# A change to a kernel

A Trainium2 kernel in raw Bass. Each change is traced through the code before it is run; then its result is given, and at the end why.

## The inputs

From the reference program:

~~~python
D_MODEL = 1024
BATCH = 1
SEQ = 512
DEPTH = 1
DA_HEADS = 8
DA_HEAD_DIM = 64
DA_V_DIM = 2 * DA_HEAD_DIM
DA_QK_WIDTH = DA_HEADS * 2 * DA_HEAD_DIM
DA_V_WIDTH = DA_HEADS * DA_V_DIM
DA_Q_BLOCK = 128
SSD_D_INNER = 2 * D_MODEL
SSD_HEAD_DIM = 64
SSD_HEADS = SSD_D_INNER // SSD_HEAD_DIM
SSD_GROUPS = 4
SSD_HEADS_PER_GROUP = SSD_HEADS // SSD_GROUPS
SSD_D_STATE = 128
SSD_BC_WIDTH = SSD_GROUPS * SSD_D_STATE
SSD_XBC_WIDTH = SSD_D_INNER + 2 * SSD_BC_WIDTH
SSD_CONV = 4
SSD_CHUNK = 256
DT_MIN = 0.001
DT_MAX = 0.1
N_BRANCHES = 2
IN_SPLITS = (DA_QK_WIDTH, DA_QK_WIDTH, DA_V_WIDTH, SSD_D_INNER, SSD_XBC_WIDTH, SSD_HEADS, N_BRANCHES * D_MODEL)
IN_WIDTH = sum(IN_SPLITS)
PEER_N_KEYS = 128
PEER_N_EXPERTS = PEER_N_KEYS * PEER_N_KEYS
PEER_HEADS = 8
PEER_TOPK = 16
PEER_QUERY_DIM = 256
PEER_HALF_DIM = PEER_QUERY_DIM // 2
PEER_TOKEN_BLOCK = 512
ALPHA = (2 * DEPTH) ** 0.25
BETA = (8 * DEPTH) ** -0.25
EPS = 1e-5
DEPTH_2 = 2
CHUNK = 64
N_MIXERS = 2
NEG = -1e30
def setup_inputs(seed=0):
    out = dict(first_inputs(seed))
    for name, value in second_inputs(seed + 1).items():
        if name != "x":
            out[name + "_2"] = value
    return out
def setup_inputs(seed=0):
    import zlib
    import numpy as np
    out = dict(_drawn_inputs(seed))
    spreads = {}
    factors = {'b_ada': 5.397,
     'conv_b': 8.0,
     'd_skip': 8.0,
     'ssd_norm_w': 6.539,
     'lambda_q1': 5.484,
     'lambda_k1': 8.0,
     'lambda_q2': 8.0,
     'lambda_k2': 8.0,
     'da_subln_w': 7.525,
     'rw_w2_2': 8.0,
     'rw_a0_2': 8.0,
     'rw_k_k_2': 8.0,
     'rw_k_a_2': 8.0,
     'rw_gn_w_2': 8.0,
     'rw_gn_b_2': 23.952,
     'ml_conv_b_2': 8.0,
     'ml_b_i_2': 64.0,
     'ml_hn_w_2': 8.0}
    for name, (base, spread) in spreads.items():
        noise = np.random.default_rng([zlib.crc32(name.encode()), seed]).standard_normal(out[name].shape)
        drawn = base * np.exp(spread * noise) if base else spread * noise
        out[name] = jnp.asarray(drawn.astype(out[name].dtype))
    for name, factor in factors.items():
        out[name] = (out[name] * factor).astype(out[name].dtype)
    return out
~~~

## The kernel

This version passes the check below. Parts that the changes do not touch are left out, as marked.

~~~python
from contextlib import ExitStack
import numpy as np
import concourse.bass as bass
from concourse import mybir
ALU = mybir.AluOpType
ACT = mybir.ActivationFunctionType
AX_X = mybir.AxisListType.X
F32 = mybir.dt.float32
F32R = mybir.dt.float32r
I32 = mybir.dt.int32
U32 = mybir.dt.uint32
P = 128
S = 512
D = 1024
KT = D // P
TB = S // P
# ... lines 17 to 41 left out
class Chain:
    def __init__(self, eng, sem):
        self.eng, self.sem, self.n = eng, sem, 0
    def restart(self):
        self.eng.sem_clear(self.sem)
        self.n = 0
    def __call__(self, ins):
        ins.then_inc(self.sem, 1)
        self.n += 1
        self.eng.wait_ge(self.sem, self.n)
class Phase:
# ... lines 53 to 57 left out
    def sb(self, name, shape, dt=F32):
        return self.ctx.enter_context(self.nc.sbuf_tensor(f"{self.name}_{name}", shape, dt))
    def ps(self, name, shape, dt=F32):
        return self.ctx.enter_context(self.nc.psum_tensor(f"{self.name}_{name}", shape, dt))
    def sem(self, name):
        s = self.ctx.enter_context(self.nc.semaphore(f"{self.name}_{name}"))
        self.sems.append(s)
        return s
# ... lines 66 to 74 left out
        last = nc.tensor.matmul(out, w[:, k], x[:, k], start=(k == 0), stop=(k == n - 1))
# ... lines 76 to 80 left out
        last = nc.tensor.matmul(out, w[1][:, k], x[0][:, k], start=False, stop=(k == n - 1))
    return last
def w_tile(dram, t, n=1):
    return dram[ds(t, n)].rearrange("a p k n -> (a p) k n")
def tile_at(buf, t):
    return buf[:, ds(t, 1)].rearrange("p a n -> p (a n)")
def setup_phase(nc, io, C):
    with Phase(nc, "setup") as ph:
        loaded, made, chain_s, v_s = ph.sem("loaded"), ph.sem("made"), ph.sem("chain"), ph.sem("vchain")
# ... lines 90 to 98 left out
        ps = ph.ps("ps", [P, 2])
        lsum = ph.sem("lsum")
        with ph.block() as block:
# ... lines 102 to 155 left out
            def _(pe):
                pe.wait_ge(made, 1)
                pe.wait_ge(lsum, 1)
                nc.tensor.matmul(ps[:], C.ones[:], lamp[:], start=True, stop=True).then_inc(lsum, 1)
            @block.scalar
            def _(act):
                act.wait_ge(lsum, 2)
                nc.scalar.activation(lame[:], ps[:], ACT.Exp).then_inc(act_s, 1)
                act.wait_ge(loaded, 32)
                nc.scalar.activation(C.csil[:, 0:16], C.v("c", 0, 16), ACT.Silu)
ADA_CHUNK, ADA_CHUNKS, ADA_FIRST = 512, 36, 4
def ada_sums(nc, link, part, w, csil, weighted):
    link(nc.vector.tensor_scalar(part, w[:, 0], csil[:, 0:1], None, ALU.mult))
    for k in range(1, KT):
# ... lines 170 to 173 left out
        else:
            ins.then_inc(weighted, 1)
HALF = ADA_CHUNK // 2
def ada_half(io, first, h):
    return io["w_ada"][first + h // 2][:, :, h % 2 * HALF:(h % 2 + 1) * HALF]
def ada_half_sums(nc, link, acc, part, w, csil, weighted):
    link(nc.vector.tensor_scalar(acc, w[:, 0], csil[:, 0:1], None, ALU.mult))
    for k in range(1, KT):
        ins = nc.vector.scalar_tensor_tensor(out=acc if k < KT - 1 else part, in0=w[:, k], scalar=csil[:, k:k + 1],
                                             in1=acc, op0=ALU.mult, op1=ALU.add)
        if k < KT - 1:
            link(ins)
        else:
            ins.then_inc(weighted, 1)
def ada_columns(nc, out, part, C):
# ... lines 189 to 194 stand in the diff
        weighted, summed, kept, chain_s = ph.sem("weighted"), ph.sem("summed"), ph.sem("kept"), ph.sem("chain")
        bias_s = ph.sem("biased")
        w = ph.sb("w", [P, ADA_FIRST, KT, ADA_CHUNK])
        part = ph.sb("part", [P, ADA_FIRST, ADA_CHUNK])
        acc = ph.ps("acc", [P, ADA_FIRST, 512])
        with ph.block() as block:
            @block.sync
            def _(sp):
                for c in range(ADA_FIRST):
                    sp.dma_start(w[:, c], w_tile(io["w_ada"], c)).then_inc(loaded[c], 16)
            @block.vector
            def _(dve):
                link = Chain(dve, chain_s)
                for c in range(ADA_FIRST):
                    dve.wait_ge(loaded[c], 16)
                    ada_sums(nc, link, part[:, c], w[:, c], C.csil[:, 0:8], weighted)
                dve.wait_ge(kept, ADA_FIRST)
                nc.vector.tensor_tensor(C.mod[:, 0:16], C.mod[:, 0:16], C.v("b_ada", 0, 16), ALU.add
                                        ).then_inc(bias_s, 1)
# ... lines 214 to 216 left out
            def _(pe):
                for c in range(ADA_FIRST):
                    pe.wait_ge(weighted, c + 1)
# ... lines 220 to 222 left out
                    last.then_inc(summed, 1)
            @block.scalar
            def _(act):
                for c in range(ADA_FIRST):
                    act.wait_ge(summed, c + 1)
                    nc.scalar.activation(C.mod[:, 4 * c:4 * c + 4], acc[:, c, 0:4], ACT.Copy).then_inc(kept, 1)
def norm_phase(nc, C, name, src, dst, groups, size, count, eps, weight=None, bias=None, center=False, mod=None,
               times=None):
    with Phase(nc, name) as ph:
        squared, summed, sqrt_in, rooted = (ph.sem(n) for n in ("squared", "summed", "sqrt_in", "rooted"))
        centered, averaged, chain_s = ph.sem("centered"), ph.sem("averaged"), ph.sem("chain")
        RING = 4
# ... lines 235 to 238 left out
        acc = ph.ps("acc", [P, 2, S])
        avg = ph.ps("avg", [P, S])
        tiles = groups * size
        with ph.block() as block:
# ... lines 243 to 270 left out
            def _(dve):
# ... lines 272 to 278 left out
                def spread(g):
                    dve.wait_ge(rooted, g + 1)
                    link(nc.vector.reciprocal(inv[:, g % 2], var[:, g % 2]))
                    for t in range(g * size, g * size + size):
# ... lines 283 to 292 left out
                        if mod is not None:
                            layer, part = mod
# ... lines 295 to 333 left out
def mixing_gates(i):
    counts = [1, 2, 1, 2, 1, 2, 1, 1, 5]
    first = sum(counts[:i])
# ... lines 337 to 393 left out
def branches_phase(nc, io, C):
# ... lines 395 to 400 left out
    with Phase(nc, "br") as ph:
        loaded = [ph.sem(f"loaded{r}") for r in range(2)]
# ... lines 403 to 412 left out
        chain_s = ph.sem("chain")
# ... lines 414 to 430 left out
        mx, nb, sums, rec = (ph.sb(n, [P, 8]) for n in ("mx", "nb", "sums", "rec"))
# ... lines 432 to 438 left out
        ea, at = flat[:, 0:20 * P], flat[:, 20 * P:30 * P]
# ... lines 440 to 453 left out
        with ph.block() as block:
# ... lines 455 to 678 left out
            def _(act):
# ... lines 680 to 734 left out
                def keep_turn(p, qb):
                    keep(f"t{qb}", p, at[:, qb * (qb + 1) // 2 * P:(qb + 1) * (qb + 2) // 2 * P],
                         part=slice(0, (qb + 1) * P))
# ... lines 738 to 833 left out
            def _(dve):
# ... lines 835 to 866 left out
                def conv(kind, n):
# ... lines 868 to 871 left out
                    col = n if kind == "x" else 16 + n + 4 * (kind == "C")
# ... lines 873 to 881 left out
                def weights(t):
                    g = t // 4
                    for h in range(2):
                        dve.wait_ge(exp_done, 2 * t + h + 1)
                        for sb in range(TB):
                            part = e[:, 2 * (t % 2) + h, cb_slice(sb)]
# ... lines 888 to 973 left out
def decay_weights(nc, dve, e, rows, col):
    for sb in range(TB):
        last = nc.vector.tensor_scalar(e[:, cb_slice(sb)], rows[:, sb * P:S], col(sb), 0.0, ALU.subtract, ALU.min)
# ... lines 977 to 990 stand in the diff
        return range(MIX_ADA * (t - 1) // LAST_ADA, MIX_ADA * t // LAST_ADA)
    def number(kind, i):
        return {"a": 0, "s": KT, "y": 2 * KT}[kind] + i
    with Phase(nc, "mix") as ph:
        loaded = [ph.sem(f"loaded{r}") for r in range(2)]
        stage_loaded = [ph.sem(f"stage_loaded{r}") for r in range(STAGE)]
        gate_loaded = [ph.sem(f"gate_loaded{r}") for r in range(2)]
        ada_loaded = [ph.sem(f"ada_loaded{r}") for r in range(RING)]
        (x_high, x_low, w_high, w_low, projected, kept, opened, mixed, m_high, m_low, weighted, summed, mod_ready,
         chain_s) = (ph.sem(n) for n in ("x_high", "x_low", "w_high", "w_low", "projected", "kept", "opened", "mixed",
                                         "m_high", "m_low", "weighted", "summed", "mod_ready", "chain"))
# ... lines 1002 to 1005 left out
        gate = ph.sb("gate", [P, 2, S])
        aw = ph.sb("aw", [P, RING, KT, HALF])
# ... lines 1008 to 1020 stand in the diff
                def load_source(b):
                    if b >= STAGE:
                        sp.wait_ge(x_low, b - STAGE + 1)
# ... lines 1024 to 1028 left out
                def load_ada(h):
                    if h >= RING:
                        sp.wait_ge(weighted, h - RING + 1)
                    sp.dma_start(aw[:, h % RING], ada_half(io, ADA_FIRST, h)).then_inc(ada_loaded[h % RING], 16)
                for t, (kind, i, half) in enumerate(W):
# ... lines 1034 to 1037 left out
                    sp.dma_start(wf[:, t % 2], src[:, KT * half:KT * half + KT]).then_inc(loaded[t % 2], 16)
# ... lines 1039 to 1050 left out
                    for h in halves_of(t - 1):
                        load_ada(h)
# ... lines 1053 to 1056 left out
                    nc.gpsimd.tensor_tensor(wl[:, t % SLOTS], wf[:, t % 2], wh[:, t % SLOTS], ALU.subtract
                                            ).then_inc(w_low, 1)
            @block.tensor
# ... lines 1060 to 1066 stand in the diff
                        pe.wait_ge(kept, r - BANKS + 1)
                    pe.wait_ge(w_low, t + 1)
                    first = {"a": 0, "s": KT + KT * half, "y": 0}[kind]
                    out, slot, parts = of(kind, i), t % SLOTS, 2 if kind == "s" else 1
                    for k in range(KT):
                        if i == 0 and kind != "y":
                            pe.wait_ge(x_low, first + k + 1)
                        if t == T - KT:
                            pe.wait_ge(m_low, k + 1)
                        at = first + k
                        nc.tensor.matmul(out, wh[:, slot, k], xh[:, at], start=(half == 0 and k == 0), stop=False)
                        nc.tensor.matmul(out, wh[:, slot, k], xl[:, at], start=False, stop=False)
                        last = nc.tensor.matmul(out, wl[:, slot, k], xh[:, at], start=False,
                                                stop=(half == parts - 1 and k == KT - 1))
                    last.then_inc(projected, 1)
# ... lines 1082 to 1084 left out
            def _(act):
                def w_highs(t):
                    if t >= T:
                        return
                    act.wait_ge(loaded[t % 2], 16 * (t // 2 + 1))
                    if t >= SLOTS:
                        act.wait_ge(projected, t - SLOTS + 1)
# ... lines 1092 to 1121 left out
            def _(dve):
                link = Chain(dve, chain_s)
                def source_low(b):
                    dve.wait_ge(x_high, b + 1)
                    nc.vector.tensor_tensor(xl[:, b], stage[:, b % STAGE], xh[:, b], ALU.subtract).then_inc(x_low, 1)
                def sums(h):
# ... lines 1128 to 1144 stand in the diff
                        return
                    r = number(kind, i)
                    dve.wait_ge(projected, t + 1)
# ... lines 1148 to 1150 left out
                    elif kind == "s":
# ... lines 1152 to 1154 left out
                        dve.sem_inc(kept, 1)
                        nc.vector.tensor_tensor(mix[:, i], mix[:, i], stage[:, i % STAGE], ALU.add).then_inc(mixed, 1)
                    else:
                        x = C.X[:, i]
                        link(nc.vector.tensor_scalar(stage[:, i % STAGE], of(kind, i), C.m(0, 2, i), None, ALU.mult))
                        dve.sem_inc(kept, 1)
# ... lines 1161 to 1167 left out
                for t in range(T + 1):
                    if t < SSD_TILES // 2:
                        source_low(KT + 2 * t)
                        source_low(KT + 2 * t + 1)
                    if t > KT and t % 2 == 1 and (t - 11) // 2 in range(KT - 1):
                        mixed_low((t - 11) // 2)
# ... lines 1174 to 1185 stand in the diff
        loaded = [ph.sem(f"loaded{r}") for r in range(SLOTS)]
        x_high, x_low, w_high, w_low, projected, kept, chain_s = (ph.sem(n) for n in (
            "x_high", "x_low", "w_high", "w_low", "projected", "kept", "chain"))
        if halves is None:
# ... lines 1190 to 1195 left out
        acc = ph.ps("acc", [P, SLOTS, S])
        COL = 48 * layer + 8 * part
        with ph.block() as block:
            @block.sync
            def _(sp):
                with sp.Fori(0, KT // SLOTS) as i:
                    for r in range(SLOTS):
                        sp.wait_ge(w_low, SLOTS * i + r + 1)
                        sp.dma_start(wf[:, r], w_tile(weights, SLOTS * i + r)).then_inc(loaded[r], 16)
            @block.gpsimd
            def _(pool):
                pool.sem_inc(w_low, SLOTS)
# ... lines 1208 to 1212 left out
            def _(act):
                def w_highs(i, r):
                    act.wait_ge(loaded[r], 16 * (i + 1))
                    act.wait_ge(projected, SLOTS * i + r + 1)
# ... lines 1217 to 1264 left out
HEADS_PEER, TOPK = 8, 16
# ... lines 1266 to 1278 left out
GROUP = 4
# ... lines 1280 to 1284 left out
def peer_phase(nc, io, C):
# ... lines 1286 to 1290 left out
    with Phase(nc, "peer") as ph:
        keys_loaded = ph.sem("keys_loaded")
        loaded = [ph.sem(f"loaded{r}") for r in range(2)]
# ... lines 1294 to 1296 left out
        gate_loaded = [ph.sem(f"gate_loaded{r}") for r in range(2)]
        names = ("x_high", "x_low", "w_high", "w_low", "projected", "evicted", "scored", "score_kept", "selected",
                 "exp_in", "exp_out", "turned", "sel_kept", "rows_ready", "crossed", "gates_kept", "weighted",
# ... lines 1300 to 1306 stand in the diff
        aout = ph.sb("aout", [P, 2, S])
        keys = ph.sb("keys", [P, 2, P])
        q = C.H[:, 0:2]
        s = C.H[:, 2:4].rearrange("p j (b n) -> p j b n", n=P)
        pairs = C.H[:, 4:6].rearrange("p j (b x y) -> p (j b) x y", x=TOPK, y=TOPK)
# ... lines 1312 to 1323 left out
        first, second = ph.sb("first", [P, 2 * GROUP, P]), ph.sb("second", [P, 2 * GROUP, P])
# ... lines 1325 to 1327 left out
               for r in range(2)]
        ain = words[:, 4096:4096 + A_RING * S].rearrange("p (r n) -> p r n", n=S)
# ... lines 1330 to 1335 stand in the diff
        turn_banks = [sc[:, 0], sc[:, 1], banks[:, 6].rearrange("p (b n) -> p b n", n=P)]
        with ph.block() as block:
            @block.sync
            def _(sp):
                sp.dma_start(keys[:], io["keys"]).then_inc(keys_loaded, 16)
                def load(t):
# ... lines 1342 to 1345 left out
                    else:
                        query, expert = peer_tile(t)
                        src = w_tile(io["w_query"], query) if expert is None else w_tile(io["u"], expert)
                    sp.dma_start(wf[:, t % 2], src).then_inc(loaded[t % 2], 16)
# ... lines 1350 to 1357 left out
                def load_weights(e):
                    if e % 4 == 0:
                        g = e // 4
                        if g >= 2:
                            sp.wait_ge(weighted, 4 * (g - 1))
                        sp.dma_start(gin[g % 2], io["gates"][:, :, 4 * g:4 * g + 4].rearrange("b p i t -> p b (i t)")
                                     ).then_inc(gate_loaded[g % 2], 16)
                    if e >= A_RING:
                        sp.wait_ge(weighted, e - A_RING + 1)
# ... lines 1367 to 1384 left out
                for e in range(P):
                    if e + A_RING - 1 < P:
# ... lines 1387 to 1392 stand in the diff
                    pool.wait_ge(w_high, t + 1)
                    nc.gpsimd.tensor_tensor(wl[:, t % SLOTS], wf[:, t % 2], wh[:, t % SLOTS], ALU.subtract
                                            ).then_inc(w_low, 1)
            @block.scalar
            def _(act):
                act.sem_inc(evicted, BANKS)
                act.sem_inc(score_kept, 1)
                act.sem_inc(gates_kept, 2)
                def w_highs(t):
                    act.wait_ge(loaded[t % 2], 16 * (t // 2 + 1))
                    if t >= SLOTS:
                        act.wait_ge(projected, t - SLOTS + 1)
                    nc.scalar.activation(wh[:, t % SLOTS], wf[:, t % 2], ACT.Copy).then_inc(w_high, 1)
                def evict(t):
                    query, e = peer_tile(t)
                    act.wait_ge(projected, t + 1)
                    if e is None:
                        if query < 2:
                            act.wait_ge(x_low, KT)
                        else:
                            act.wait_ge(scored, 2 * (query // 2))
                        nc.scalar.activation(q[:, query % 2], acc[:, t % BANKS], ACT.Copy).then_inc(evicted, 1)
                    else:
                        if e >= 2:
                            act.wait_ge(act_stored[e % 2], 16 * (e // 2))
                        nc.scalar.activation(aout[:, e % 2], acc[:, t % BANKS], ACT.Gelu).then_inc(evicted, 1)
# ... lines 1419 to 1464 left out
            def _(pe):
# ... lines 1466 to 1493 left out
                def add_values(e, slot, begin=False, end=False):
# ... lines 1495 to 1503 left out
                    last.then_inc(projected, 1)
# ... lines 1505 to 1522 left out
                with pe.Fori(0, (SCORE_TILES - GATE_AT - GATE_TILES) // SLOTS) as i:
# ... lines 1524 to 1529 left out
                with pe.Fori(1, P // SLOTS - 1) as i:
                    for m in range(SLOTS):
# ... lines 1532 to 1537 stand in the diff
                    dve.wait_ge(x_high, k + 1)
                    nc.vector.tensor_tensor(xl[:, k], C.H[:, k], xh[:, k], ALU.subtract).then_inc(x_low, 1)
                dve.sem_inc(crossed, 2)
                dve.wait_ge(x_low, KT)
                link = Chain(dve, chain_s)
                grid = [P, TB, TOPK, TOPK]
                with dve.Fori(0, HEADS_PEER) as i:
# ... lines 1545 to 1560 left out
                    at = ds(i * TOPK, TOPK)
# ... lines 1562 to 1586 left out
                def weights(e):
# ... lines 1588 to 1592 left out
                    nc.vector.tensor_tensor(wts[:, e % 2].rearrange(split, t=GATE_BLOCK),
                                            ain[:, e % A_RING].rearrange(split, t=GATE_BLOCK),
                                            gin[e // 4 % 2][:, :, e % 4], ALU.mult).then_inc(weighted, 1)
                weights(0)
                for e in range(P):
                    if e + 1 < P:
                        weights(e + 1)
# ... lines 1600 to 1613 stand in the diff
CHUNK = 64
CHUNKS = S // CHUNK
DECAY = -float(np.exp(-0.5))
SCRATCH = {"logits": (2 * KT, P, S), "cum": (SSD_HEADS, S), "branches": (KT + SSD_TILES, P, S), "stabilisers": (2, 8, S), "gates": (S // 32, P, P, 32),
           "acts": (P, P, S)}
def swiglu_phases(nc, io, C, layer):
    with ExitStack() as ctx:
        hid_h = ctx.enter_context(nc.sbuf_tensor(f"hid_h{layer}", [P, FF_TILES, S], F32R))
        hid_l = ctx.enter_context(nc.sbuf_tensor(f"hid_l{layer}", [P, FF_TILES, S], F32R))
        with Phase(nc, f"up{layer}") as ph:
            BANKS, SLOTS = 4, 2
            loaded = [ph.sem(f"loaded{r}") for r in range(SLOTS)]
            (x_high, x_low, w_high, w_low, projected, silu_done, made, kept, hid_high) = (ph.sem(n) for n in (
                "x_high", "x_low", "w_high", "w_low", "projected", "silu_done", "made", "kept", "hid_high"))
# ... lines 1628 to 1641 stand in the diff
                @block.gpsimd
                def _(pool):
                    pool.sem_inc(w_low, SLOTS)
                    with pool.Fori(0, ROUNDS) as i:
                        for b in range(BANKS):
                            pool.wait_ge(w_high, BANKS * i + b + 1)
                            nc.gpsimd.tensor_tensor(wl[:, b % SLOTS], wf[:, b % SLOTS], wh[:, b % SLOTS], ALU.subtract
                                                    ).then_inc(w_low, 1)
# ... lines 1650 to 1658 stand in the diff
                                if b == 0:
                                    pe.wait_ge(x_low, k + 1)
                                nc.tensor.matmul(acc[:, b], wh[:, s, k], xh[:, k], start=(k == 0), stop=False)
                                nc.tensor.matmul(acc[:, b], wh[:, s, k], xl[:, k], start=False, stop=False)
                                last = nc.tensor.matmul(acc[:, b], wl[:, s, k], xh[:, k], start=False,
                                                        stop=(k == KT - 1))
                            last.then_inc(projected, 1)
                @block.scalar
                def _(act):
                    act.sem_inc(silu_done, 2)
                    def w_highs(i, b):
                        s = b % SLOTS
                        act.wait_ge(loaded[s], 32 * i + 16 * (b // SLOTS + 1))
                        act.wait_ge(projected, BANKS * i + b + 1)
                        nc.scalar.activation(wh[:, s], wf[:, s], ACT.Copy).then_inc(w_high, 1)
                    def silu(i, n):
                        act.wait_ge(projected, BANKS * i + 2 * n + 1 + SLOTS)
                        act.wait_ge(made, 2 * i + n + 1)
                        nc.scalar.activation(act_sb[:, n], acc[:, 2 * n], ACT.Silu).then_inc(silu_done, 1)
# ... lines 1678 to 1691 left out
                    for b in range(SLOTS):
                        w_highs(0, b)
                        for k in range(4 * b, 4 * b + 4):
                            nc.scalar.activation(xh[:, k], C.H[:, k], ACT.Copy).then_inc(x_high, 1)
                    with act.Fori(0, ROUNDS - 1) as i:
                        turn(i, True)
                    turn(ROUNDS - 1, False)
                @block.vector
                def _(dve):
                    dve.sem_inc(made, 2)
                    dve.sem_inc(kept, 2)
# ... lines 1703 to 1709 stand in the diff
                            dve.wait_ge(kept, 2 * i + n + 1)
                            nc.vector.tensor_tensor(prod[:, n], act_sb[:, n], acc[:, 2 * n + 1], ALU.mult
                                                    ).then_inc(made, 1)
# ... lines 1713 to 1721 stand in the diff
        small_loaded, mixed, projected, kept, small_done, part_done, diff_s = (ph.sem(n) for n in (
            "small_loaded", "mixed", "projected", "kept", "small_done", "part_done", "diff"))
        w = ph.sb("w", [P, 2, KT, P])
# ... lines 1725 to 1736 stand in the diff
        with ph.block() as block:
# ... lines 1738 to 1756 stand in the diff
                    nc.vector.tensor_tensor(diff[:, k, 1:S], C.H[:, k, 0:S - 1], C.H[:, k, 1:S], ALU.subtract)
# ... lines 1758 to 1776 stand in the diff
                        last = nc.vector.scalar_tensor_tensor(out=xs[:, n % 2, k], in0=diff[:, k],
# ... lines 1778 to 1796 stand in the diff
                        for r in range(2):
                            pe.wait_ge(loaded[r], 16 * (i + 1))
                            pe.wait_ge(kept, 2 * i + r + 1)
# ... lines 1800 to 1807 stand in the diff
                    product(nc, sacc[0:cols[1] - cols[0], n], ws[:, :, cols[0]:cols[1]], xs[:, (n + 3) % 2], KT
                            ).then_inc(small_done, 1)
                    if n < 2:
# ... lines 1811 to 1817 stand in the diff
                with act.Fori(0, 12) as i:
                    for r in range(2):
                        act.wait_ge(projected, 2 * i + r + 3)
                        nc.scalar.activation(tile_at(rkv, 2 * i + r), acc[:, r], ACT.Copy).then_inc(kept, 1)
# ... lines 1822 to 1856 left out
def rwkv_heads_phase(nc, io, C, rkv, wl, al, gl, gl2):
# ... lines 1858 to 1860 left out
    with Phase(nc, "rw") as ph:
# ... lines 1862 to 1867 left out
        chain_s = ph.sem("chain")
# ... lines 1869 to 1901 left out
        with ph.block() as block:
# ... lines 1903 to 1907 left out
            def _(pe):
# ... lines 1909 to 1945 left out
                def spread(name, j, rows):
                    out = begin(name, j)
                    for b in range(TB):
                        at = slice(b * P, (b + 1) * P)
# ... lines 1950 to 1953 left out
                def chain(j, c):
# ... lines 1955 to 2193 left out
            def _(dve):
# ... lines 2195 to 2240 left out
                def next_state(j, c):
                    dve.wait_ge(chained, 6 * j + c)
                    at = slice(c * CHUNK, (c + 1) * CHUNK)
# ... lines 2244 to 2370 left out
def mlstm_phase(nc, io, C):
# ... lines 2372 to 2376 left out
    SCORE_AT = [(0, 0, S), (1, 0, 384), (2, 0, 256), (1, 384, P)]
    with Phase(nc, "ml") as ph:
        loaded = [ph.sem(f"loaded{r}") for r in range(2)]
# ... lines 2380 to 2386 left out
        chain_s = ph.sem("chain")
# ... lines 2388 to 2407 left out
        def source(kind, n):
            first = {"q": 0, "k": 4, "v": 8, "g": 16}
# ... lines 2410 to 2412 left out
        with ph.block() as block:
# ... lines 2414 to 2437 left out
            def _(pe):
# ... lines 2439 to 2470 left out
                def scores(h):
# ... lines 2472 to 2475 left out
                    for sb in (0, 1, 3, 2):
                        n, at, width = SCORE_AT[sb]
# ... lines 2478 to 2683 left out
            def _(dve):
# ... lines 2685 to 2703 left out
                def weights(h):
                    dve.wait_ge(exp_done, h + 1)
                    parts = [e[:, buf(h), cb_slice(sb)] for sb in range(TB)]
# ... lines 2707 to 2710 left out
                    def weigh(sb):
                        n, at, width = SCORE_AT[sb]
# ... lines 2713 to 2801 left out
        def sb(name, shape):
            return ctx.enter_context(nc.sbuf_tensor(name, shape, F32))
# ... lines 2804 to 2815 left out
class Consts:
    def __init__(self, nc, ctx):
        def sb(name, shape, dt=F32):
            return ctx.enter_context(nc.sbuf_tensor(name, shape, dt))
        self.X, self.H = sb("X", [P, KT, S]), sb("H", [P, KT, S])
        self.vec = sb("vec", [P, VEC_COLS])
        self.mod = sb("mod", [P, 144])
        self.csil = sb("csil", [P, 16])
        self.ones, self.ones_bd, self.ident = sb("ones", [P, P]), sb("ones_bd", [P, P]), sb("ident", [P, P])
# ... lines 2825 to 2829 left out
    def v(self, name, k=0, n=1):
        return self.vec[:, ds(VEC_AT[name] + k, n)]
    def m(self, layer, part, k):
        col = 48 * layer + 8 * part + k
# ... lines 2834 to 2836 left out
        C = Consts(nc, ctx)
# ... lines 2838 to 2849 left out
def columns(v):
    return np.asarray(v).reshape(-1, P).T
def layouts(i):
# ... lines 2853 to 2857 left out
        "w_ada": np.concatenate([tiles(w, 512) for w in (i["w_ada"][0], i["ada_w_2"][0], i["ada_w_2"][1])]),
# ... lines 2859 to 2872 left out
    parts = {
# ... lines 2874 to 2900 left out
        "w_rw": tiles(big),
# ... lines 2902 to 2917 left out
    io = {k: nc.dram_tensor(f"in_{k}", a.shape, mybir.dt.from_np(a.dtype), kind="ExternalInput").ap()
          for k, a in arrays.items()}
    io["out"] = nc.dram_tensor("out_x", (P, KT, S), F32, kind="ExternalOutput").ap()
    for name, shape in SCRATCH.items():
        io[name] = nc.dram_tensor(name, shape, F32).ap()
# ... lines 2923 to 2926 left out
~~~

## The check

Each version is built for the chip and then run in the instruction-level simulator with its race detector on. The run must end, and the outputs must be finite and agree with the reference within bounds. A version can fail by a data race, a semaphore race, a deadlock, NaN or inf, wrong values, a read of memory that it has not written, or a refusal by the build. The simulator fills memory that was never written with NaN and refuses most reads of bytes that still belong to an earlier tile. The race detector takes semaphore waits and drains, with what follows from them, as order. Queue order serves between TensorE's matmuls and transposes, except in the row-tile case below; on another engine it does not order a compute instruction's write after an earlier compute instruction's read, whatever the distance. It also counts as data races, when nothing orders them, two engines on one PSUM bank and 32-partition quadrant, reads included; two matmuls from different row tiles of one tiling mode into one bank and quadrant; and two Pool instructions in which different Q7 cores both read or both write the same 16 partitions, the cores being counted from each operand's start partition. A wait on an engine's compute instruction covers its earlier compute instructions. Most reads of SBUF or PSUM bytes last written under another tensor's name are refused, padding included.

## Change 1, to the kernel above

~~~diff
--- before.py
+++ after.py
@@ -189,6 +189,21 @@
     for n in range(HALF // P):
         last = nc.tensor.matmul(out[:, n:n + 1], part[:, n * P:(n + 1) * P], C.ones[:, 0:1], start=True, stop=True)
     return last
+PIECES = 24
+def ada_piece(io, layer, n):
+    c, h = divmod(n, 2)
+    return io["w_ada"][12 * layer + c][:, 4 * h:4 * h + 4]
+def ada_step(nc, acc, out, w, csil, k):
+    if k == 0:
+        return nc.vector.tensor_scalar(acc, w, csil[:, 0:1], None, ALU.mult)
+    return nc.vector.scalar_tensor_tensor(out=out if k == KT - 1 else acc, in0=w, scalar=csil[:, k:k + 1], in1=acc,
+                                          op0=ALU.mult, op1=ALU.add)
+def add_bias(nc, C, link, layer, sums):
+    at = 48 * layer
+    link(nc.vector.tensor_tensor(C.mod[:, at:at + 48], sums, C.v("b_ada", at, 48), ALU.add))
+    for part_n in (1, 4):
+        col = at + 8 * part_n
+        link(nc.vector.tensor_scalar(C.mod[:, col:col + 8], C.mod[:, col:col + 8], 1.0, None, ALU.add))
 def ada_phase(nc, io, C):
     with Phase(nc, "ada") as ph:
         loaded = [ph.sem(f"loaded{r}") for r in range(ADA_FIRST)]
@@ -977,14 +992,13 @@
     return last
 MIX_TILES = [("a", i, 0) for i in range(KT)] + [("s", i, h) for i in range(KT) for h in range(2)] + [
     ("y", i, 0) for i in range(KT)]
-MIX_ADA = 40
+MIX_ADA = 16
 def mix_phase(nc, io, C):
     W = MIX_TILES
     T = len(W)
     BANKS, SLOTS, STAGE, RING = 5, 2, 4, 3
     SOURCES = KT + SSD_TILES
-    LAST_ADA = 28
-    OF_LAYER0 = 16
+    LAST_ADA = 20
     def halves_of(t):
         if not 1 <= t <= LAST_ADA:
             return range(0)
@@ -1008,13 +1022,10 @@
         part = ph.sb("part", [P, 2, HALF])
         bank = ph.ps("bank", [P, BANKS, S])
         asum = ph.ps("asum", [P, 2, HALF])
-        mods = ph.ps("mods", [P, 2, 512])
+        mods = ph.ps("mods", [P, 2 * MIX_ADA])
         mix = C.H
         def of(kind, i):
             return bank[:, number(kind, i) % BANKS]
-        def columns_of(h):
-            layer = h >= OF_LAYER0
-            return mods[:, int(layer), 2 * (h - OF_LAYER0 * layer):2 * (h - OF_LAYER0 * layer) + 2]
         with ph.block() as block:
             @block.sync
             def _(sp):
@@ -1060,7 +1071,7 @@
             def _(pe):
                 def columns(h):
                     pe.wait_ge(weighted, h + 1)
-                    ada_columns(nc, columns_of(h), part[:, h % 2], C).then_inc(summed, 1)
+                    ada_columns(nc, mods[:, 2 * h:2 * h + 2], part[:, h % 2], C).then_inc(summed, 1)
                 for t, (kind, i, half) in enumerate(W):
                     r = number(kind, i)
                     if half == 0 and r >= BANKS:
@@ -1128,17 +1139,11 @@
                     dve.wait_ge(ada_loaded[h % RING], 16 * (h // RING + 1))
                     if h >= 2:
                         dve.wait_ge(summed, h - 1)
-                    csil = C.csil[:, 0:8] if h < OF_LAYER0 else C.csil[:, 8:16]
-                    ada_half_sums(nc, link, asum[:, h % 2], part[:, h % 2], aw[:, h % RING], csil, weighted)
-                def finish(layer):
-                    dve.wait_ge(summed, MIX_ADA if layer else OF_LAYER0)
-                    at, end = (48, 96) if layer else (16, 48)
-                    link(nc.vector.tensor_tensor(C.mod[:, at:end], mods[:, layer, 0:end - at], C.v("b_ada", at, end - at),
-                                                 ALU.add))
-                    for part_n in (1, 4):
-                        col = 48 * layer + 8 * part_n
-                        if layer or part_n == 4:
-                            link(nc.vector.tensor_scalar(C.mod[:, col:col + 8], C.mod[:, col:col + 8], 1.0, None, ALU.add))
+                    ada_half_sums(nc, link, asum[:, h % 2], part[:, h % 2], aw[:, h % RING], C.csil[:, 0:8], weighted)
+                def finish():
+                    dve.wait_ge(summed, MIX_ADA)
+                    link(nc.vector.tensor_tensor(C.mod[:, 16:48], mods[:], C.v("b_ada", 16, 32), ALU.add))
+                    link(nc.vector.tensor_scalar(C.mod[:, 32:40], C.mod[:, 32:40], 1.0, None, ALU.add))
                 def take(t):
                     kind, i, half = W[t]
                     if kind == "s" and half == 0:
@@ -1174,12 +1179,11 @@
                     if t == T - KT:
                         take(t - 1)
                         mixed_low(KT - 1)
-                        finish(0)
+                        finish()
                     for h in halves_of(t):
                         sums(h)
                     if t >= 1 and t != T - KT:
                         take(t - 1)
-                finish(1)
 def split_residual_phase(nc, C, name, weights, kt, layer, part, alpha, src=None, halves=None):
     SLOTS = 2
     with Phase(nc, name) as ph:
@@ -1300,7 +1304,10 @@
                  "wt_high", "wt_low")
         (x_high, x_low, w_high, w_low, projected, evicted, scored, score_kept, selected, exp_in, exp_out, turned,
          sel_kept, rows_ready, crossed, gates_kept, weighted, wt_high, wt_low) = (ph.sem(n) for n in names)
+        piece_loaded = [ph.sem(f"piece_loaded{r}") for r in range(2)]
+        stepped, columns_s, x_done = (ph.sem(n) for n in ("stepped", "columns", "x_done"))
         chain_s = ph.sem("chain")
+        parts = ph.sb("parts", [P, 8, ADA_CHUNK])
         xh, xl = ph.sb("xh", [P, KT, S], F32R), ph.sb("xl", [P, KT, S], F32R)
         wf = ph.sb("wf", [P, 2, KT, P])
         wh, wl = ph.sb("wh", [P, SLOTS, KT, P], F32R), ph.sb("wl", [P, SLOTS, KT, P], F32R)
@@ -1330,6 +1337,15 @@
         wts = words[:, 6144:6144 + 2 * S].rearrange("p (r n) -> p r n", n=S)
         twh, twl = ph.sb("twh", [P, 2, S], F32R), ph.sb("twl", [P, 2, S], F32R)
         banks = ph.ps("y", [P, KT, S])
+        tables = (first, second)
+        def part_of(c):
+            if c < 8:
+                return parts[:, c]
+            c, h = divmod(c - 8, 2)
+            return tables[c][:, 4 * h:4 * h + 4].rearrange("p a n -> p (a n)")
+        def step_at(e):
+            n = e - 8
+            return n if 0 <= n < 12 * KT else None
         acc = banks[:, 0:2]
         sc = banks[:, 2:4].rearrange("p j (b n) -> p j b n", n=P)
         cross = banks[:, 4:6].rearrange("p j (b n) -> p j b n", n=P)
@@ -1387,6 +1403,12 @@
                         load_weights(e + A_RING - 1)
                     if e + SLOTS < P:
                         load(SCORE_TILES + e + SLOTS)
+                    if e % 4 == 1 and (e - 5) // 4 in range(PIECES):
+                        n = (e - 5) // 4
+                        if n >= 2:
+                            sp.wait_ge(stepped, 4 * (n - 1))
+                        sp.dma_start(C.H[:, 4 * (n % 2):4 * (n % 2) + 4], ada_piece(io, 1, n)
+                                     ).then_inc(piece_loaded[n % 2], 16)
             @block.gpsimd
             def _(pool):
                 for t in range(TILES):
@@ -1532,6 +1554,13 @@
                         add_values(SLOTS * i + m, m)
                 for m in range(SLOTS):
                     add_values(P - SLOTS + m, m, end=(m == SLOTS - 1))
+                pe.wait_ge(stepped, 12 * KT)
+                pe.wait_ge(x_done, 1)
+                for c in range(12):
+                    for n in range(4):
+                        last = nc.tensor.matmul(banks[:, 0, 4 * c + n:4 * c + n + 1], part_of(c)[:, n * P:(n + 1) * P],
+                                                C.ones[:, 0:1], start=True, stop=True)
+                last.then_inc(columns_s, 1)
             @block.vector
             def _(dve):
                 for k in range(KT):
@@ -1600,14 +1629,26 @@
                     dve.wait_ge(wt_high, e + 1)
                     nc.vector.tensor_tensor(twl[:, e % 2], wts[:, e % 2], twh[:, e % 2], ALU.subtract
                                             ).then_inc(wt_low, 1)
+                    if step_at(e) is not None:
+                        c, k = divmod(step_at(e), KT)
+                        n = 2 * c + k // 4
+                        if k % 4 == 0:
+                            dve.wait_ge(piece_loaded[n % 2], 16 * (n // 2 + 1))
+                        if k:
+                            dve.wait_ge(stepped, KT * c + k)
+                        ada_step(nc, part_of(c), part_of(c), C.H[:, 4 * (n % 2) + k % 4], C.csil[:, 8:16], k
+                                 ).then_inc(stepped, 1)
                 dve.wait_ge(projected, TILES)
                 dve.wait_ge(wt_low, P)
                 link.restart()
                 for k in range(KT):
                     r = k % 2
                     link(nc.vector.tensor_scalar(wts[:, r], banks[:, k], C.m(0, 5, k), None, ALU.mult))
+                    dve.sem_inc(x_done, 1)
                     nc.vector.scalar_tensor_tensor(out=C.X[:, k], in0=C.X[:, k], scalar=ALPHA, in1=wts[:, r],
                                                    op0=ALU.mult, op1=ALU.add)
+                dve.wait_ge(columns_s, 1)
+                add_bias(nc, C, link, 1, banks[:, 0, 0:48])
     norm_phase(nc, C, "ln2", C.X, C.X, 1, KT, D, EPS_LN, weight=lambda t: C.v("ln2_g", t),
                bias=lambda t: C.v("ln2_b", t), center=True)
 FF_TILES = 22
@@ -1628,14 +1669,37 @@
             xh, xl = ph.sb("xh", [P, KT, S], F32R), ph.sb("xl", [P, KT, S], F32R)
             wf = ph.sb("wf", [P, SLOTS, KT, P])
             wh, wl = ph.sb("wh", [P, SLOTS, KT, P], F32R), ph.sb("wl", [P, SLOTS, KT, P], F32R)
+            piece_loaded = [ph.sem(f"piece_loaded{r}") for r in range(2)]
+            stepped, columns_s, chain_s = (ph.sem(n) for n in ("stepped", "columns", "chain"))
+            part = ph.sb("part", [P, 2, ADA_CHUNK])
+            asum, mods = ph.ps("asum", [P, 2, ADA_CHUNK]), ph.ps("mods", [P, 48])
             act_sb, prod = ph.sb("act", [P, 2, S]), ph.sb("prod", [P, 2, S])
             acc = ph.ps("acc", [P, BANKS, S])
             ROUNDS = FF_TILES // 2
+            def pieces(at):
+                n = PIECES * (at - 2) // 18
+                end = PIECES * (at - 1) // 18
+                return range(n, end) if layer == 0 and 2 <= at < 20 else range(0)
             with ph.block() as block:
                 @block.sync
                 def _(sp):
-                    with sp.Fori(0, ROUNDS) as i:
+                    def load_piece(n):
+                        if n == 0:
+                            sp.wait_ge(x_low, KT)
+                        if n >= 2:
+                            sp.wait_ge(stepped, 4 * (n - 1))
+                        sp.dma_start(C.H[:, 4 * (n % 2):4 * (n % 2) + 4], ada_piece(io, 2, n)
+                                     ).then_inc(piece_loaded[n % 2], 16)
+                    for i in range(ROUNDS):
                         for b in range(BANKS):
+                            if b % 2 == 0:
+                                at = 2 * i + b // 2
+                                if layer == 0 and at == 1:
+                                    load_piece(0)
+                                    load_piece(1)
+                                for n in pieces(at - 2):
+                                    if n + 2 < PIECES:
+                                        load_piece(n + 2)
                             sp.wait_ge(w_low, BANKS * i + b + 1)
                             sp.dma_start(wf[:, b % SLOTS], w_tile(io["w_gu"], i * BANKS + (2 * FF_TILES * layer + b))
                                          ).then_inc(loaded[b % SLOTS], 16)
@@ -1650,9 +1714,19 @@
                 @block.tensor
                 def _(pe):
                     pe.sem_inc(projected, SLOTS)
-                    with pe.Fori(0, ROUNDS) as i:
+                    def columns(c):
+                        pe.wait_ge(stepped, KT * (c + 1))
+                        for n in range(4):
+                            last = nc.tensor.matmul(mods[:, 4 * c + n:4 * c + n + 1], part[:, c % 2, n * P:(n + 1) * P],
+                                                    C.ones[:, 0:1], start=True, stop=True)
+                        last.then_inc(columns_s, 1)
+                    for i in range(ROUNDS):
                         for b in range(BANKS):
                             s = b % SLOTS
+                            if b % 2 == 0:
+                                for n in pieces(2 * i + b // 2 - 1):
+                                    if n % 2:
+                                        columns(n // 2)
                             pe.wait_ge(w_low, BANKS * i + b + 1 + SLOTS)
                             pe.wait_ge(silu_done if b % 2 == 0 else made, 2 * i + b // 2 + 1)
                             for k in range(KT):
@@ -1703,7 +1777,18 @@
                     for k in range(KT):
                         dve.wait_ge(x_high, k + 1)
                         nc.vector.tensor_tensor(xl[:, k], C.H[:, k], xh[:, k], ALU.subtract).then_inc(x_low, 1)
-                    with dve.Fori(0, ROUNDS) as i:
+                    link = Chain(dve, chain_s)
+                    def steps(n):
+                        c, h = divmod(n, 2)
+                        dve.wait_ge(piece_loaded[h], 16 * (c + 1))
+                        if h == 0 and c >= 2:
+                            dve.wait_ge(columns_s, c - 1)
+                        for k in range(4 * h, 4 * h + 4):
+                            if k:
+                                dve.wait_ge(stepped, KT * c + k)
+                            ada_step(nc, asum[:, c % 2], part[:, c % 2], C.H[:, k], C.csil[:, 8:16], k
+                                     ).then_inc(stepped, 1)
+                    for i in range(ROUNDS):
                         for n in range(2):
                             dve.wait_ge(projected, BANKS * i + 2 * n + 2 + SLOTS)
                             dve.wait_ge(silu_done, 2 * i + n + 3)
@@ -1713,9 +1798,13 @@
                             dve.wait_ge(hid_high, 2 * i + n + 1)
                             nc.vector.tensor_tensor(tile_at(hid_l, 2 * i + n), prod[:, n], tile_at(hid_h, 2 * i + n),
                                                     ALU.subtract).then_inc(kept, 1)
+                            for m in pieces(2 * i + n):
+                                steps(m)
+                    if layer == 0:
+                        dve.wait_ge(columns_s, 12)
+                        add_bias(nc, C, link, 2, mods[:])
         split_residual_phase(nc, C, f"down{layer}", io["w_down"][KT * layer:KT * layer + KT], FF_TILES, 1 + layer, 5, 1.0,
                              halves=(hid_h, hid_l))
-LATER = 24
 def rwkv_project_phase(nc, io, C, rkv, wl, al, gl, gl2):
     with Phase(nc, "rwproj") as ph:
         loaded = [ph.sem(f"loaded{r}") for r in range(2)]
@@ -1725,12 +1814,6 @@
         ws = ph.sb("ws", [P, KT, 288])
         diff = ph.sb("diff", [P, KT, S])
         xs = ph.sb("xs", [P, 2, KT, S])
-        ada_loaded = [ph.sem(f"ada_loaded{r}") for r in range(2)]
-        weighted, summed, mod_s, chain_s = (ph.sem(n) for n in ("weighted", "summed", "mod", "chain"))
-        aw = ph.sb("aw", [P, 2, KT, HALF])
-        part = ph.sb("part", [P, LATER // 2, HALF])
-        asum = ph.ps("asum", [P, 2, HALF])
-        mods = ph.ps("mods", [P, 2 * LATER])
         acc = ph.ps("acc", [P, 2, S])
         sacc = ph.ps("sacc", [P, 4, S])
         parts = (0, 2, 3, 1, 4, 5)
@@ -1738,19 +1821,10 @@
             @block.sync
             def _(sp):
                 sp.dma_start(ws[:], io["w_rw_small"]).then_inc(small_loaded, 16)
-                def load_ada(h):
-                    if h >= 2:
-                        sp.wait_ge(weighted, h - 1)
-                    sp.dma_start(aw[:, h % 2], ada_half(io, 24, h)).then_inc(ada_loaded[h % 2], 16)
-                for t in range(24):
-                    sp.wait_ge(projected, t + 1)
-                    sp.dma_start(w[:, t % 2], w_tile(io["w_rw"], t)).then_inc(loaded[t % 2], 16)
-                    if t < 14:
-                        load_ada(t)
-                    if t >= 16:
-                        load_ada(t - 2)
-                for h in range(22, LATER):
-                    load_ada(h)
+                with sp.Fori(0, 12) as i:
+                    for r in range(2):
+                        sp.wait_ge(projected, 2 * i + r + 1)
+                        sp.dma_start(w[:, r], w_tile(io["w_rw"], 2 * i + r)).then_inc(loaded[r], 16)
             @block.vector
             def _(dve):
                 for k in range(KT):
@@ -1758,19 +1832,7 @@
                     nc.vector.tensor_scalar(diff[:, k, 0:1], C.H[:, k, 0:1], -1.0, None, ALU.mult
                                             ).then_inc(diff_s, 1)
                 dve.wait_ge(diff_s, KT)
-                link = Chain(dve, chain_s)
-                def sums(first):
-                    for h in range(first, first + LATER // 2):
-                        if h >= LATER // 2:
-                            dve.wait_ge(summed, h - LATER // 2 + 1)
-                        dve.wait_ge(ada_loaded[h % 2], 16 * (h // 2 + 1))
-                        ada_half_sums(nc, link, asum[:, h % 2], part[:, h % (LATER // 2)], aw[:, h % 2],
-                                      C.csil[:, 8:16], weighted)
                 for n, which in enumerate(parts):
-                    if n == 2:
-                        sums(0)
-                    if n == 3:
-                        sums(LATER // 2)
                     if n >= 2:
                         dve.wait_ge(part_done, n - 1)
                     for k in range(KT):
@@ -1778,19 +1840,9 @@
                                                               scalar=C.v("mix", 8 * which + k), in1=C.H[:, k],
                                                               op0=ALU.mult, op1=ALU.add)
                     last.then_inc(mixed, 1)
-                dve.wait_ge(summed, LATER)
-                nc.vector.tensor_tensor(C.mod[:, 96:144], mods[:], C.v("b_ada", 96, 48), ALU.add).then_inc(mod_s, 1)
-                dve.wait_ge(mod_s, 1)
-                for part_n in (1, 4):
-                    col = 96 + 8 * part_n
-                    nc.vector.tensor_scalar(C.mod[:, col:col + 8], C.mod[:, col:col + 8], 1.0, None, ALU.add)
             @block.tensor
             def _(pe):
                 pe.sem_inc(projected, 2)
-                def columns(first):
-                    for h in range(first, first + LATER // 2):
-                        pe.wait_ge(weighted, h + 1)
-                        ada_columns(nc, mods[:, 2 * h:2 * h + 2], part[:, h % (LATER // 2)], C).then_inc(summed, 1)
                 for n in range(3):
                     pe.wait_ge(mixed, n + 1)
                     with pe.Fori(4 * n, 4 * n + 4) as i:
@@ -1800,8 +1852,6 @@
                             product(nc, acc[:, r], w[:, r], xs[:, n % 2], KT).then_inc(projected, 1)
                     pe.wait_ge(projected, 2 + 8 * (n + 1))
                     pe.sem_inc(part_done, 1)
-                    if n == 1:
-                        columns(0)
                 pe.wait_ge(small_loaded, 16)
                 for n, cols in enumerate(((0, 64), (64, 128), (128, 256))):
                     pe.wait_ge(mixed, n + 4)
@@ -1811,7 +1861,6 @@
                         pe.wait_ge(small_done, n + 1)
                         pe.sem_inc(part_done, 1)
                 product(nc, sacc[0:32, 3], ws[:, :, 256:288], xs[:, 1], KT).then_inc(small_done, 1)
-                columns(LATER // 2)
             @block.scalar
             def _(act):
                 act.sem_inc(kept, 2)
~~~

### Trace

1. Hunks in order.
- Helpers `ada_piece`, `ada_step` and `add_bias` are new: half-chunk addresses in `w_ada`, one accumulation step, and the final bias plus 1.0.
- Mix: `MIX_ADA` 40→16, `LAST_ADA` 28→20; `mods` shrinks to [P, 32]; `finish` has no layer argument; the tail `finish(1)` goes.
- Peer: new `piece_loaded`, `stepped`, `columns_s`, `x_done`, and `parts` (16 KiB). Layer 1's sums use `C.H` as staging and `first`/`second` as four more partials; the columns go to `banks[:, 0]`.
- Up: three `Fori` loops are unrolled, PSUM `asum` and `mods` and SBUF `part` are added, and layer 0 computes layer 2's sums through `C.H`.
- Rwproj: all ada work is removed and sync returns to a `Fori`.

2. Coverage. `ada_phase` makes chunks 0..3, columns 0:16. Mix makes 16 halves from chunk 4, which is chunks 4..11, columns 16:48. `ada_piece(io, 1, n)` gives 12 + n//2, so 12..23; layer 2 gives 24..35. Each chunk makes four columns, 4c+n, so 48 per layer. `csil[:, 8:16]` was used for both later layers in the old lines. `add_bias` adds 1.0 to parts 1 and 4; in mix only part 4 (32:40) remains, as the old `if layer or part_n == 4` had it.

3. Mix timing. `halves_of(20)` is range(16*19//20, 16) = [15], and `halves_of(1)` is empty. `finish()` runs at t = T-KT = 24, before `take` for any "y" tile reads `C.m(0, 2, i)`. It waits `summed` 16. Can PE deliver that? Its column calls lie in omitted lines, but the last half's sums are at DVE t = 20, and PE first needs DVE's `m_low` at tile 24. PE then writes no more columns, so one bank for `mods` raises no PE/DVE collision in `finish`: all 16 increments precede the read. `mods[:]` is 32 wide, matching 16:48.

4. Peer staging. Load n is issued at e = 5+4n, last n = 23 at e = 97. Is `C.H` still live at e = 5? q, s and pairs were score and selection buffers. At e = 5, `load_weights(8)` waits `weighted` ≥ 5, and weights(0) already consumes `io["gates"]` loaded for all 16 blocks, which depends on the selection chain. The omitted lines may give C.H[:, 6:8] another use; nothing printed shows a value-phase one.

5. Peer ring. n = 2 waits `stepped` ≥ 4, which is piece 0's four steps; n = 23 waits 88, pieces 0..21. Thus n and n+2 never share a semaphore in flight. DVE waits 16*(n//2+1) on `piece_loaded[n % 2]`. Step index is e-8: piece 0 at e = 8..11, last step 95 at e = 103. Cycle question: sync at e = 13 needs DVE to finish e = 11. That needs weights(12), whose `ain` was loaded at sync e = 9 (A_RING is 4 from the 4096/6144 offsets), and value tiles up to 14 were issued by sync e = 12. Sync is ahead of every such need visible.

6. Peer accumulation is in place. For k > 0 DVE waits `stepped` ≥ 8c+k, exactly the previous step, so read-after-write is held by semaphore. The Trainium skill's Vector engine page warns that DRAIN alone does not give this; the wait does. k = 0 writes the tile first, so no unwritten bytes are read. Both SBUF inputs start at partition 0. c = 8 begins at e = 72 on `first`: [:, 0:4] of [P, 8, 128] is 512 wide; c = 11 is `second`[:, 4:8]. Their earlier selection uses precede the gates load, hence this write.

7. Peer columns. PE waits `stepped` 96 and `x_done` 1. `x_done` is incremented after `link(...)` has waited on the read of `banks[:, 0]`, since `Chain.__call__` ends in `wait_ge`. PE then writes bank 0 while DVE reads banks 1..7: different banks. Could the increment fire before the read completes? The preceding wait is on the engine-attached increment, so no. `start=True` clears bits, not data, so earlier columns survive. DVE waits `columns_s` 1, on the last matmul, which covers the earlier ones. `add_bias` has one PSUM input and links every write before its reader.

8. Peer space. `parts` adds 16 KiB. The printed buffers are well short of the limit, but lines 1312-1323 hide some, so the total cannot be formed.

9. Up space. PSUM: asum 2, mods 1, acc 4, so 7 banks. SBUF: hid 88, X and H 32, xh/xl 32, wf 8, wh/wl 16, act/prod 8, part 4 is 188 KiB plus small constants, against about 208.

10. Up schedule. pieces(2)=[0], (3)=[1], (4)=[2,3], (5)=[4], (6)=[5], (7)=[6,7], (16)=[18,19], (18)=[21], (19)=[22,23]. Sync loads 0 and 1 at turn 1 after `x_low` KT; each `x_low` follows its `x_high`, so both readers of `C.H` are done. Piece n+2 loads two turns after n's: piece 4 at sync turn 6 although DVE steps it in turn 5. Is that a cycle? Sync reaches turn 6 once turn 5's tiles are issued, then waits `stepped` 12, which is DVE turn 4. No dependence on turn 5. At the end, 22 loads at sync turn 19, and 23 at turn 20, waiting `stepped` 88 from DVE turn 18; DVE turn 19 then proceeds.

11. PE in turn 4 does columns(0), waiting `stepped` 8 from DVE turn 3, which needs `hid_high` for turn 3. ACT's `turn` order is omitted. `w_highs` can only run for turn 4's tiles before PE projects them; if ACT put a turn-5 copy before turn 3's `hid_high`, this would lock. Nothing printed shows that order. PE last: pieces(19) at turn 20 gives columns(11), so `columns_s` reaches 12.

12. Up buffers. Chunk c reuses `part[c % 2]` after `columns_s` ≥ c-1, which is columns(c-2). Piece 4 (turn 5) needs columns(0), PE turn 4; piece 8 (turn 8) needs columns(2), PE turn 7. `asum` is DVE only, and the k=1 wait of chunk c-1 covers chunk c-2's last read. Odd pieces land in C.H[:, 4:8], read as k = 4..7. After up, `down` is fed by `halves`, so `C.H` appears dead; its body is omitted.

13. Rwproj. `projected` starts at 2 and sync waits 2i+r+1, the same counts as before. PE adds 3 plus 2 to `part_done`; DVE needs at most 4. Removed waits go with the buffers they guarded. Layer 1's columns are ready since peer, layer 2's since swiglu 0; the printed residual parts read 48:96 and 96:144 only from later phases.

14. Weighing. No fault is met. Remaining doubt is peer's SBUF total and ACT's hidden turn order. The riskiest new access is PE overwriting `banks[:, 0]` beside DVE's eviction, closed by `pe.wait_ge(x_done, 1)` after the linked read. The forecast is a pass.

Verdict before the run: it passes the check (chance of passing: 75 in 100).

### Result

The version passed the check. It also gave the right result on a Trainium2 chip.

## Why change 1 passed

A near version deadlocked:

~~~text
DeadlockException: Deadlock detected!
simulate(): machine quiescent with 52 timeline(s) still parked — deadlock:
  core 0 I-11291: parked on SemWait { wait: SyncWait { sync_type: semaphore, id: 190, ant_name: Some("peer_loaded1"), wait_mode: sem_ge_imm, wait_value: Some(1264), wait_reg: None }, receive_overhead_ns: 4 }
  core 0 I-13110: parked on SemWait { wait: SyncWait { sync_type: semaphore, id: 219, ant_name: Some("peer_wt_low"), wait_mode: sem_ge_reg, wait_value: None, wait_reg: Some("PE_tmp_13107") }, receive_overhead_ns: 29 }
~~~

From that version to this one:

~~~diff
--- before.py
+++ after.py
@@ -1404,6 +1404,6 @@
                     if e + SLOTS < P:
                         load(SCORE_TILES + e + SLOTS)
-                    if e % 4 == 0 and e // 4 < PIECES:
-                        n = e // 4
+                    if e % 4 == 1 and (e - 5) // 4 in range(PIECES):
+                        n = (e - 5) // 4
                         if n >= 2:
                             sp.wait_ge(stepped, 4 * (n - 1))
@@ -1694,6 +1694,11 @@
                         for b in range(BANKS):
                             if b % 2 == 0:
-                                for n in pieces(2 * i + b // 2 + 1):
-                                    load_piece(n)
+                                at = 2 * i + b // 2
+                                if layer == 0 and at == 1:
+                                    load_piece(0)
+                                    load_piece(1)
+                                for n in pieces(at - 2):
+                                    if n + 2 < PIECES:
+                                        load_piece(n + 2)
                             sp.wait_ge(w_low, BANKS * i + b + 1)
                             sp.dma_start(wf[:, b % SLOTS], w_tile(io["w_gu"], i * BANKS + (2 * FF_TILES * layer + b))
~~~

The place most easily broken is the queue order of sync in the value loop: one queue issues both the tile loads and the piece loads, and a piece load waits on DVE.

In this version piece n is issued at e = 5+4n and waits `stepped` ≥ 4(n-1), so DVE must finish e = 4n+3. That turn first calls `weights(4n+4)`. With the ring of 4 that the offsets suggest, its input was loaded at sync e = 4n+1, four turns earlier.

The near version used `if e % 4 == 0 and e // 4 < PIECES:`. At e = 8, piece 2 waits for `stepped` 4, the step of DVE e = 11. That turn begins with `weights(12)`, whose load is issued only at sync e = 9. Sync and DVE wait on each other.

The message does not print those two waits. It names `peer_loaded1` at 1264 = 16·79, which is `w_highs(157)`. If there are 144 score tiles and SLOTS is 4, tile 157 is the one sync would load at e = 9. PE's park on `peer_wt_low` is then likely downstream.

The second hunk removes a like cycle, not run: sync turn 3 loaded piece 3 behind `stepped` 8, which needs DVE turn 3, before issuing turn 3's weight tiles.

The rule comes from the code: a wait blocks every later load on its queue.

The trace in hindsight. Step 5 decided it: sync e = 13 needs DVE e = 11, whose `weights(12)` input was loaded at sync e = 9. Recounted, that holds, and for general n the lead is e = 4n+1 against 4n+5.

Step 5's "value tiles up to 14" rests on SLOTS 2, which is not printed; the message points to 4, so likely up to 16 at e = 12. The ring of 4 is inferred from offsets. No other recounted number is false.

Step 10 closes the up phase: piece 5 at turn 6 waits 16, still DVE turn 4.

Steps 4, 8, 11 and 12 leaned on left-out lines; the pass settles for this build and run the later use of `C.H`, peer space and ACT's turn order.

To carry over. When a queue that feeds a consumer also gains loads that wait on that consumer's progress, compute the consumer turn each wait needs and check that every input of that turn was issued earlier on the queue.
